# A change to a kernel

A Trainium2 kernel in raw Bass. Each change is traced through the code before it is run; then its result is given, and at the end why.

## The inputs

From the reference program:

~~~python
D_MODEL = 1024
BATCH = 1
SEQ = 512
DEPTH = 1
D_INNER = D_MODEL
M_WIDTH = D_INNER // 2
M_HEADS = 4
M_HEAD_DIM = M_WIDTH // M_HEADS
H_WIDTH = D_INNER - M_WIDTH
H_GROUPS = 8
HYENA_ORDER = 2
N_DIR = 2
CHUNK = 128
FILTER_EMB = 33
FILTER_HIDDEN = 64
N_SIN = 3
DECAY_TARGET = 1e-2
FAST_DECAY_PCT = 0.3
SLOW_DECAY_PCT = 1.5
D_FF = 4 * D_MODEL
N_GATE = 2 * N_DIR * M_HEADS
EPS = 1e-6
OFF_MQ = 0
OFF_MK = OFF_MQ + M_WIDTH
OFF_HV = OFF_MK + M_WIDTH
OFF_HX1 = OFF_HV + H_WIDTH
OFF_HX2 = OFF_HX1 + H_WIDTH
N_CONV = OFF_HX2 + H_WIDTH
OFF_MV = N_CONV
OFF_MO = OFF_MV + M_WIDTH
OFF_GATE = OFF_MO + M_WIDTH
N_IN = OFF_GATE + N_GATE
CHUNK_2 = 64
HEAD_DIM = 64
POOL_WINDOWS = (2, 4, 8, 16)
POOL_WIDTH = D_MODEL // 4
POOL_GROUP = POOL_WIDTH // len(POOL_WINDOWS)
DSA_WIDTH = 3 * D_MODEL // 8
DSA_HEADS = DSA_WIDTH // HEAD_DIM
FOX_WIDTH = 3 * D_MODEL // 8
FOX_HEADS = FOX_WIDTH // HEAD_DIM
MIX_WIDTH = POOL_WIDTH + DSA_WIDTH + FOX_WIDTH
IDX_HEADS = 8
IDX_DIM = 32
def setup_inputs(seed=0):
    out = dict(first_inputs(seed))
    for name, value in second_inputs(seed + 1).items():
        if name != "x":
            out[name + "_2"] = value
    return out
def setup_inputs(seed=0):
    import zlib
    import numpy as np
    out = dict(_drawn_inputs(seed))
    spreads = {}
    factors = {'norm_g_2': 8.0, 'pool_scale_2': 4.036, 'fox_bf_2': 2.813, 'final_g_2': 2.805}
    for name, (base, spread) in spreads.items():
        noise = np.random.default_rng([zlib.crc32(name.encode()), seed]).standard_normal(out[name].shape)
        drawn = base * np.exp(spread * noise) if base else spread * noise
        out[name] = __import__('jax').numpy.asarray(drawn.astype(out[name].dtype))
    for name, factor in factors.items():
        out[name] = (out[name] * factor).astype(out[name].dtype)
    return out
~~~

## The kernel

This version passes the check below. Parts that the changes do not touch are left out, as marked.

~~~python
from contextlib import ExitStack
import numpy as np
import concourse.bass as bass
from concourse import mybir
F32 = mybir.dt.float32
ALU = mybir.AluOpType
ACT = mybir.ActivationFunctionType
AX_X = mybir.AxisListType.X
P = 128
S = 512
NT = S // P
D = 1024
ND = D // P
HALF = D // 2
MH = 4
ND2 = 2 * MH
# ... lines 17 to 45 left out
ROW_MLP_PRE = ROW_MIX_PRE + ND
ROW_MLSTM_W = ROW_MLP_PRE + ND
ROW_HYENA_W = ROW_MLSTM_W + MH
ROW_NORM2 = ROW_HYENA_W + MH
ROW_POOL = ROW_NORM2 + ND
N_ROWS = ROW_POOL + PW // P
NSLOT = 3
def weight_groups():
# ... lines 54 to 59 left out
    return {
# ... lines 61 to 64 left out
        "mk": ("w_in", 512, 512, ch(4, 512)),
        "mv": ("w_in", OFF_MV, 512, tok("mv", 0, 512)),
        "mo": ("w_in", OFF_MO, 512, tok("mo", 0, 512)),
        "out0": ("w_out", 0, 512, tok("mx00", 0, 512)),
        "out1": ("w_out", 512, 512, tok("mx01", 0, 512)),
        "index": ("w_in_2", OFF_IQ, 296, many("iq", IH * ID) + [(("ik", 0), "rep", 256, P)] + tok("iw", 288, IH)),
        "fq": ("w_in_2", OFF_FQ, AW, many("fq", AW)),
        "fk": ("w_in_2", OFF_FK, AW, many("fk", AW)),
        "fg": ("w_in_2", OFF_FG, AW + AH, [(("ff", 0), "ch", AW, AH)] + tok("fg", 0, AW)),
        "fv": ("w_in_2", OFF_FV, AW, tok("fv", 0, AW)),
        "dq": ("w_in_2", OFF_DQ, AW, many("dq", AW)),
        "dk": ("w_in_2", OFF_DK, AW, many("dk", AW)),
        "dv": ("w_in_2", OFF_DV, AW, tok("dv", 0, AW)),
        "dg": ("w_in_2", OFF_DG, AW, tok("dg", 0, AW)),
        "pool": ("w_in_2", 0, 512, many("pv", PW) + many("pg", PW, PW)),
        "fin0": ("w_out_2", 0, 512, tok("fx0", 0, 512)),
        "fin1": ("w_out_2", 512, 512, tok("fx1", 0, 512)),
    }
GROUPS = weight_groups()
GROUP_ORDER = ["hv", "hx1", "hx2", "mq", "mk", "mv", "mo", "out0", "out1", "index", "fq", "fk", "fg", "fv",
               "dq", "dk", "dv", "pool", "dg", "fin0", "fin1"]
CHANNELS = {"out0": [("yT", j) for j in range(ND)],
            "fin0": [("mix_pool", j) for j in range(PW // P)] + [("mT", j) for j in range(6)]}
BETWEEN = {0: "dq", 1: "dk", 3: "dv", 5: "pool", 8: "dg"}
LAG = 2
HEADS = [("f", h) for h in range(AH)] + [("d", h) for h in range(AH)]
def psum_order():
    def group(g):
        return [name for name, *_ in GROUPS[g][3]]
    def turned(lo, hi):
        return [("cvT", n) for n in range(lo, hi)]
    def norm(s):
        return [("nT", s, t, half) for t in range(NT) for half in range(2)]
# ... lines 98 to 113 stand in the diff
    o += norm(2) + group("index")
    o += [("ix", i, h) for i in range(1, NT) for h in range(IH)]
    for g in ("fq", "fk", "fg", "fv"):
        o += group(g)
    for n, (kind, h) in enumerate(HEADS):
        o += scores_of(kind, h)
        if n >= LAG:
            o += values_of(*HEADS[n - LAG])
        if n in BETWEEN:
            o += group(BETWEEN[n])
    for head in HEADS[-LAG:]:
        o += values_of(*head)
    o += [("mix_pool", j) for j in range(PW // P)] + [("mT", j) for j in (3, 4, 5)]
    o += group("fin0") + [("mT", j) for j in (0, 1, 2)] + group("fin1")
    return o
def scores_of(kind, h):
    return ([("nF", h)] if kind == "f" else []) + [(kind + "s", h, i) for i in range(NT)]
def values_of(kind, h):
    return [(kind + "T", h, i) for i in range(NT)] + [(kind + "o", h)]
def bank_table():
    order = psum_order()
    assert len(set(order)) == len(order)
    return {name: (n % 8, n // 8) for n, name in enumerate(order)}
def constants():
    f32 = np.float32
    n = np.concatenate([np.arange(0, S, 2), np.arange(1, S, 2)])
    ang = np.pi * (((2 * np.arange(S // 2)[None, :] + 1) * n[:, None]) % (4 * S)) / (2 * S)
    dft = np.stack([np.cos(ang), np.sin(ang)]).astype(f32)
    bands = (EMB - 1) // 2
# ... lines 143 to 159 left out
    rows[:MH, -2] = 1
    rows[MH:, -1] = 1
# ... lines 162 to 166 left out
def build_program(nc, a, out):
    BANK = bank_table()
    with ExitStack() as ctx:
# ... lines 170 to 175 left out
        xT = sb("xT", [P, ND, S])
# ... lines 177 to 193 left out
        sumsq_m, rstd_m = sb("sumsq_m", [P, MH, NT]), sb("rstd_m", [P, MH, NT])
        gcol = sb("gcol", [P, 4, NT, ND2])
        decay = sb("decay", [P, ND2, NT])
# ... lines 197 to 200 left out
        gate_w = sb("gate_w", [P, ND, 16])
        gate_w2 = sb("gate_w2", [P, ND, GF + ND2])
# ... lines 203 to 208 left out
        main = sb("main", [P, int(main_kb * 256)])
        def at(kb, *shape, parts=P):
            n = int(np.prod(shape))
            o = int(round(kb * 256))
            assert o + n <= main_kb * 256, (kb, shape)
            v = main[0:parts, o:o + n]
            if len(shape) == 2:
                v = v.rearrange("p (a b) -> p a b", b=shape[1])
            if len(shape) == 3:
                v = v.rearrange("p (a b c) -> p a b c", b=shape[1], c=shape[2])
            return v
        spec = [[at(16 * q + 8 * c, NT, S) for c in range(2)] for q in range(2)]
        dft_out = at(32, 2, NF, S)
        dft_in = at(40, 2, NT, S // 2)
        tap_sum = [at(48, NT, S), at(64, NT, S)]
        tap_dif = [at(56, NT, S), at(72, NT, S)]
        sig = [at(48, NT, S), at(56, NT, S), at(64, NT, S)]
        window = at(96, NT, S)
        filt_w4 = at(104, 2 * S * 2, parts=FHID)
        xn_first = at(112.25, NT, D)
        window_b = at(128.25, S)
        zT = at(130.25, S, parts=EMB)
        hidden = at(132.25, S, parts=FHID)
        filt_w = [at(134.25, FHID, parts=EMB), at(134.5, FHID, parts=FHID), at(134.75, FHID, parts=FHID)]
        colrows = at(135, P, parts=N_ROWS)
        frows = at(135.5, FHID, parts=6)
        sin_arg, sin_turn = at(48, S, parts=FHID), at(50, S, parts=FHID)
        taps_b = [at(28 + 2 * n, S) for n in range(2)]
        conv_buf = [at(112.25 + 2 * n, S) for n in range(8)]
        conv = {n: conv_buf[n % 8 if n >= 8 else (n + 4) % 8] for n in range(NCT)}
        wave = [at(128.25 + 2 * n, S) for n in range(4)]
        wave_tmp = [at(76 + 2 * n, S) for n in range(2)]
        qT, kT = at(80, MH, S), at(88, MH, S)
        ktok = at(96, MH, NT, P)
        v1 = at(104, NT, MH * (P + 1)).rearrange("p t (h c) -> p t h c", h=MH)
        o_gate = x[:, 0:2, :].rearrange("p a b -> p (a b)").rearrange("p (t c) -> p t c", t=NT)
        hm = at(0, NT, HALF)
        x_rows = x[0:ND2, 2:4, :].rearrange("p a b -> p (a b)").rearrange("p (t c) -> p t c", c=S)
        r_e, r_lf = (at(72 + 2 * n, S, parts=ND2) for n in range(2))
        r_den, r_in, r_w, r_m = (at(128.25 + 2 * n, S, parts=ND2) for n in range(4))
        r_a, r_b, r_i, r_f = (x_rows[:, n, :] for n in range(4))
        s_mask = [[at(48 + 4 * n + 2 * d, NT, P) for d in range(2)] for n in range(2)]
        wts = [[at(kb + 2 * d, NT, P) for d in range(2)] for kb in (112.25, 32)]
        kw = [[[at(kb + 4 + 1.5 * d + 0.5 * c, P) for c in range(3)] for d in range(2)] for kb in (112.25, 32)]
        state = [[at(kb + 7 + 1.75 * d, 3, P + 1) for d in range(2)] for kb in (112.25, 32)]
        inter = [at(kb + 10.5, NT, P + 1) for kb in (112.25, 32)]
        nd = [at(kb + 12.75, NT, P + 1) for kb in (112.25, 32)]
        sq_h, sq_m = at(16, NT, HALF), at(24, NT, HALF)
        act = at(0, NFF, S)
        mlp_slot = [at(64 + 16 * n, 4096) for n in range(2)]
        xn_mlp = at(96, NT, D)
        mixed = at(112, NT, D)
        relu = [at(128 + 2 * n, S) for n in range(4)]
        iqT, ikT = at(0, 2, S), at(4, S)
        pvT, pgT = at(6, 2, S), at(10, 2, S)
        qkT = {"fq": at(14, 3, S), "fk": at(20, 3, S), "dq": at(26, 3, S), "dk": at(32, 3, S)}
        vtok = {"f": at(38, NT, AW), "d": at(50, NT, AW)}
        gtok = {"f": at(44, NT, AW), "d": at(56, NT, AW)}
        score, work = at(62, 3, S), at(68, 3, S)
        prob = [at(kb, 10 * P) for kb in (74, 79, 110)]
        probT = [at(84 + 5 * n, 10, P) for n in range(2)]
        nf_bc = [at(94 + 2 * n, S) for n in range(2)]
        otok = {"f": at(98, NT, AW), "d": at(104, NT, AW)}
        rdot = [at(112 + 2 * n, S) for n in range(2)]
        f_f, f_a, f_n = (at(116 + 2 * n, S, parts=AH) for n in range(3))
        win = [at(122, S), at(124, S), at(126, S), at(132, S), at(134, S)]
        wik = at(128, ND, P)
        inv_count = at(128, 2, S)
        ps = [ctx.enter_context(nc.psum_tensor(f"bank{n}", [P, 512], F32)) for n in range(8)]
        bank_full = [sem(f"bank_full{n}") for n in range(8)]
        bank_free = [sem(f"bank_free{n}") for n in range(8)]
        slot_loaded = [sem(f"slot_loaded{n}") for n in range(NSLOT)]
        mlp_loaded = [sem(f"mlp_loaded{n}") for n in range(2)]
        (ld_cols, ld_masks, ld_filter, ld_window, ld_dft, ld_rows, ld_gate, ld_fb, ld_mix_post,
         ld_mlp_post, ld_final, ld_pool, ld_count, stored) = (sem("ld_" + n) for n in (
             "cols masks filter window dft rows gate fb mix_post mlp_post final pool count stored").split())
        dve_step, act_step, pool_step = sem("dve_step"), sem("act_step"), sem("pool_step")
        consts_set, v1_ones = sem("consts_set"), sem("v1_ones")
# ... lines 287 to 307 left out
        def full(eng, name):
            b, k = BANK[name]
            eng.wait_ge(bank_full[b], k + 1)
            return ps[b]
        def free(ins, name):
            return ins.then_inc(bank_free[BANK[name][0]], 1)
# ... lines 314 to 333 left out
        def _(sp):
# ... lines 335 to 370 left out
            for kind in range(2):
                for d in range(2):
                    o = (2 * d + kind) * MH
                    sp.dma_start(gbias[d * MH:(d + 1) * MH, kind:kind + 1],
                                 a["b_gates"][o:o + MH].rearrange("(r o) -> r o", o=1)).then_inc(ld_rows, 16)
# ... lines 376 to 385 left out
            sp.wait_ge(gated, MH)
            full(sp, ("bc", MH - 1, 1))
# ... lines 388 to 390 left out
            full(sp, ("yT", MH - 1))
            w_up = a["w_mlp_in"].rearrange("(k p) n -> p k n", p=P)
            first = [BANK[("ff1", f)] for f in range(8)]
            for n in range(2):
                sp.dma_start(mlp_slot[n].rearrange("p (k n) -> p k n", k=ND), w_up[:, :, 512 * n:512 * (n + 1)])\
                  .then_inc(mlp_loaded[n], 16)
            with sp.Fori(1, NFF // 8) as i:
                for n in range(2):
                    b, k = first[4 * n + 3]
                    sp.wait_ge(bank_full[b], k + i)
                    sp.dma_start(mlp_slot[n].rearrange("p (k n) -> p k n", k=ND),
# ... lines 402 to 429 left out
        def _(pe):
# ... lines 431 to 441 left out
            def project(g):
                _, _, _, tiles = GROUPS[g]
                banks = {}
                for half in range(2):
# ... lines 446 to 448 left out
                    for name, kind, c0, n in tiles:
                        if half == 0:
                            banks[name] = tile(name)
                        for kk in range(4):
# ... lines 453 to 462 left out
                            mm = pe.matmul(o, l, r, start=(k == 0), stop=(k == ND - 1))
# ... lines 464 to 503 left out
            for n in (1, 2):
                turn_norm(0, 2 * n - 2)
                turn_norm(0, 2 * n - 1)
                if n == 2:
# ... lines 508 to 510 left out
                    for k in range(ND):
                        mm = pe.matmul(o[0:GF + ND2, :], gate_w2[:, k, :], xT[:, k, :], start=(k == 0), stop=(k == ND - 1))
# ... lines 513 to 550 left out
            def spectrum(q):
                for n in range(8 + 4 * q, 12 + 4 * q):
                    taken(pe, ("cvT", n))
                if q:
                    pe.wait_ge(long_ready, NT)
                for f in range(NF):
                    for c in range(2):
                        for odd in range(2):
                            transform(("US"[c], q, f, odd), c, f, odd, sig[q])
            def back(q):
                pe.wait_ge(spec_ready, NF * (q + 1))
                for t in range(NT):
                    o = tile(("y", q, t))
                    for c in range(2):
                        for f in range(NF):
                            k = f + NF * ((t // NF + c) % 2)
                            mm = pe.matmul(o[:, :], dft_out[:, c, f, t * P:(t + 1) * P], spec[q][1 - c][:, k, :],
                                           start=(c + f == 0), stop=(c == 1 and f == NF - 1))
                    made(mm, ("y", q, t))
            spectrum(0)
            project("mk")
            back(0)
            pe.wait_ge(rows_ready, 1)
            o = tile(("gcol",))
            for n, row in enumerate((r_i, r_a, r_b, r_lf)):
                for c in range(NT):
                    k = (n * NT + c) * ND2
                    mm = pe.transpose(o[:, k:k + ND2], row[:, c * P:(c + 1) * P], ident8)
            made(mm, ("gcol",))
# ... lines 580 to 591 stand in the diff
                    cs = slice(c * P, (c + 1) * P)
                    mm = pe.matmul(o[:, cs], kT[:, h, cs], qT[:, h, cs], start=True, stop=True)
                made(mm, ("s", h))
                for d in range(2):
                    r = d * MH + h
                    made(pe.matmul(tile(("bc", h, d))[:, :], ident8[:, r:r + 1].broadcast_to([ND2, P]), r_f, start=True, stop=True), ("bc", h, d))
                    o = tile(("up", h, d))
                    pe.wait_ge(kw_ready, 2 * h + d + 1)
                    for t in range(NT):
                        taken(pe, ("mv", t))
                    for c in range(3):
                        n = c if d == 0 else NT - 1 - c
                        mm = pe.matmul(o[:, c * (P + 1):(c + 1) * (P + 1)], kw[h % 2][d][c], v1[:, n, h, :], start=True, stop=True)
                    made(mm, ("up", h, d))
            def head_end(h):
                for d in range(2):
                    o = tile(("in", h, d))
                    taken(pe, ("up", h, d))
                    for c in range(1, NT):
                        n = c if d == 0 else NT - 1 - c
                        mm = pe.matmul(o[:, (c - 1) * (P + 1):c * (P + 1)], qT[:, h, n * P:(n + 1) * P], state[h % 2][d][:, c - 1, :],
                                       start=True, stop=True)
                    made(mm, ("in", h, d))
                    pe.wait_ge(p_ready, 2 * h + d + 1)
                    for m in range(2):
                        o = tile(("nd", h, d, m))
                        for j in range(2):
                            n = 2 * m + j
                            mm = pe.matmul(o[:, j * (P + 1):(j + 1) * (P + 1)], wts[h % 2][d][:, n, :], v1[:, n, h, :],
                                           start=True, stop=True)
                        made(mm, ("nd", h, d, m))
            def turn_out(j):
                if j < MH:
                    pe.wait_ge(yn_m_ready, j + 1)
                else:
                    pe.wait_ge(yn_h_ready, NT)
                source = hm if j < MH else sig[2]
                o = tile(("yT", j))
# ... lines 630 to 643 stand in the diff
            head_begin(3)
            head_end(2)
            turn_out(0)
            head_end(3)
            turn_out(1)
            begin_early("out0", (4, 5, 6, 7, 0, 1))
            for j in (2, 3):
                turn_out(j)
            finish_late("out0", (2, 3))
            project("out1")
            for t in range(NT):
                turn_norm(1, t)
            wait_norm(1)
            first = [BANK[("ff1", f)] for f in range(8)]
            at_tile[0] += NFF
            with pe.Fori(0, NFF // 8) as i:
                for j in range(8):
                    b, k = first[j]
                    if j % 4 == 0:
                        pe.wait_ge(mlp_loaded[j // 4], 16 * i + 16)
                    pe.wait_ge(bank_free[b], k + i)
                    w = mlp_slot[j // 4].rearrange("p (k n) -> p k n", k=ND)
                    for k in range(ND):
                        mm = pe.matmul(ps[b][:, :], w[:, k, (j % 4) * P:(j % 4 + 1) * P], xT[:, k, :],
                                       start=(k == 0), stop=(k == ND - 1))
                    mm.then_inc(bank_full[b], 1)
            down = [tile(("ff2", n)) for n in range(2 * NT)]
            for g in range(NFF // 4):
                pe.wait_ge(mlp_loaded[g % 2], 16 * (NFF // 8 + g // 2 + 1))
# ... lines 673 to 764 left out
        def _(ac):
# ... lines 766 to 780 left out
            def normed(s, t):
                _, n, xn = NORMS[s]
                ac.wait_ge(rstd_ready[n], t + 1)
                ac.activation(xn[:, t, :], x[:, t, :], ACT.Copy, scale=rstd[:, n, t:t + 1]).then_inc(xn_ready, 1)
# ... lines 785 to 804 left out
            def take_turned(n):
# ... lines 806 to 808 left out
                free(ac.activation(sig[q][:, :, j * P:(j + 1) * P],
                                   full(ac, name)[:, :].rearrange("p (t c) -> p t c", t=NT), ACT.Copy), name)
# ... lines 811 to 822 left out
            def take_even(o, name):
                free(ac.activation(o, full(ac, name)[:, :], ACT.Copy), name)
            def take_spectrum(q):
                for f in range(NF):
                    if q or f:
                        ac.wait_ge(spec_ready, NF * q + f)
                    for c in range(2):
                        take_even(wave[2 * c], ("US"[c], q, f, 0))
            for q in range(2):
                for c in range(2):
                    for f in range(NF):
                        take_even(spec[q][c][:, f, :], ("K", q, c, f, 0))
            for n in range(12, 16):
                conv_bias(n)
            for n in range(8, 12):
                take_turned(n)
            ac.wait_ge(gate_abs, 1)
            done(ac.activation(r_a, r_a, ACT.Exp, scale=-1.0))
            ac.activation(r_a, r_a, ACT.Ln, bias=one_col[0:ND2, :]).then_inc(softplus_ready, 1)
            for n in range(16, 20):
                conv_bias(n)
            for n in range(12, 16):
                take_turned(n)
            ac.wait_ge(exp_args, 1)
            ac.activation(r_den, r_den, ACT.Exp, scale=-1.0).then_inc(exps_ready, 1)
            ac.activation(r_in, r_in, ACT.Exp).then_inc(exps_ready, 1)
            ac.activation(r_w, r_w, ACT.Exp).then_inc(exps_ready, 1)
            ac.activation(dec8[:, :], dec8[:, :], ACT.Exp).then_inc(exps_ready, 1)
            for n in range(4):
                conv_bias(n)
            for n in range(16, 20):
                take_turned(n)
            take_spectrum(0)
            for n in range(4, 8):
                conv_bias(n)
            for n in range(8):
                taken(ac, ("cv", n))
                if n < 4:
# ... lines 861 to 874 stand in the diff
                    ac.activation(w, w, ACT.Exp).then_inc(wts_ready, 1)
            def head_end(h):
                for d in range(2):
                    name = ("in", h, d)
                    o = full(ac, name)
                    if d or h >= 2:
                        for m in range(2):
                            taken(ac, ("nd", h, 0, m) if d else ("nd", h - 2, 1, m))
                    for c in range(1, NT):
                        n = c if d == 0 else NT - 1 - c
                        i = ac.activation(inter[h % 2][:, n, :], o[:, (c - 1) * (P + 1):c * (P + 1)], ACT.Copy,
                                          scale=gcol[:, 2, n, d * MH + h:d * MH + h + 1])
                    free(i, name)
            def take_out(j):
                name = ("yT", j)
                row = ROW_MLSTM_W + j if j < MH else ROW_HYENA_W + j - MH
                o = full(ac, name)[:, :]
                to = xT[:, j, :]
                if j >= MH:
# ... lines 894 to 907 stand in the diff
            head_begin(3)
            head_end(2)
            take_out(0)
            head_end(3)
            for j in range(1, MH):
                take_out(j)
            for t in range(NT):
                taken(ac, ("mx00", t))
                square(1, 0, t, mixed[:, t, 0:512])
            renew(1, lambda t: [(1, ("mx01", t))])
            first = [BANK[("ff1", f)] for f in range(8)]
            with ac.Fori(0, NFF // 8) as i:
                for j in range(8):
                    b, k = first[j]
                    ac.wait_ge(bank_full[b], i + (k + 1))
                    ac.wait_ge(act_ready, 8 * i + (j + 1))
                    ac.activation(relu[j % 4], ps[b][:, :], ACT.Relu).then_inc(bank_free[b], 1)
            renew(2, lambda t: [(half, ("ff2", 2 * t + half)) for half in range(2)])
            for j in range(2):
                name = ("iq", j)
                free(ac.activation(iqT[:, j, :], full(ac, name)[:, :], ACT.Copy), name)
            name = ("ik", 0)
            free(ac.activation(ikT, full(ac, name)[:, :], ACT.Copy), name)
            n = 0
            for i in range(1, NT):
                for h in range(IH):
                    name = ("ix", i, h)
                    o = full(ac, name)
                    if n >= 2:
                        ac.wait_ge(rdot_used, n - 1)
                    free(ac.activation(rdot[n % 2][:, 0:(i + 1) * P], o[:, 0:(i + 1) * P], ACT.Relu), name)
                    n += 1
            def take(g):
                for name, kind, _, _ in GROUPS[g][3]:
                    o = full(ac, name)
                    what, j = name
                    if what in ("fq", "dq"):
                        i = ac.activation(qkT[what][:, j, :], o[:, :], ACT.Copy, scale=HD ** -0.5)
                    elif what in ("fk", "dk"):
                        i = ac.activation(qkT[what][:, j, :], o[:, :], ACT.Copy)
                    elif what in ("fv", "dv"):
                        i = ac.activation(vtok[what[0]][:, j, :], o[:, 0:AW], ACT.Copy)
                    elif what in ("fg", "dg"):
                        i = ac.activation(gtok[what[0]][:, j, :], o[:, 0:AW], ACT.Silu)
                    elif what == "pv":
                        i = ac.activation(pvT[:, j, :], o[:, :], ACT.Copy)
                    elif what == "pg":
# ... lines 955 to 957 left out
                    free(i, name)
# ... lines 959 to 965 left out
            def forget_rows(n, h):
# ... lines 967 to 969 left out
                free(ac.activation(nf_bc[n % 2], full(ac, name)[:, :], ACT.Copy), name)
# ... lines 971 to 979 left out
            def take_probs(n, kind, h):
                at0 = 0
                for i in range(NT):
# ... lines 983 to 987 left out
                    free(ac.activation(probT[n % 2][:, at0:at0 + i + 1, :],
                                       o[:, 0:(i + 1) * P].rearrange("p (s c) -> p s c", s=i + 1), ACT.Copy), name)
# ... lines 990 to 1000 left out
            for j in (3, 4, 5, 0, 1, 2):
                name = ("mT", j)
                free(ac.activation(xT[:, 2 + j, :], full(ac, name)[:, :], ACT.Copy), name)
# ... lines 1004 to 1008 left out
        def _(ve):
            done = stepper(ve, dve_step)
            def take_norm(s, t):
                row = NORMS[s][0]
                for half in range(2):
                    name = ("nT", s, t, half)
                    weight = scol(row + 4 * half, 4).rearrange("p (d o) -> p d o", o=1).broadcast_to([P, 4, P])
                    free(ve.tensor_tensor(xT[:, 4 * half:4 * half + 4, t * P:(t + 1) * P],
                                          full(ve, name)[:, :].rearrange("p (d n) -> p d n", d=4), weight, ALU.mult), name)
            def sine_arg(n):
                name = ("f", n)
                free(ve.tensor_scalar(sin_arg, full(ve, name)[0:FHID, :], fcol[:, n:n + 1], fcol[:, 3 + n:4 + n],
# ... lines 1021 to 1028 left out
            free(ve.tensor_copy(colv[:, :], full(ve, ("cols",))[:, 0:N_ROWS]), ("cols",))
            free(ve.tensor_copy(fcol[:, :], full(ve, ("fcols",))[0:FHID, 0:6]), ("fcols",))
# ... lines 1031 to 1033 left out
            for n in (1, 2):
                take_norm(0, 2 * n - 2)
                take_norm(0, 2 * n - 1)
                if n == 2:
# ... lines 1038 to 1041 left out
                    free(ve.tensor_scalar(r_f, o[GF:GF + ND2, :], gbias[:, 1:2], None, ALU.add), ("gate",))
                sine_arg(n)
            conv_count = [0]
            def short_conv(lo):
                for n in range(lo, lo + 4):
# ... lines 1047 to 1051 left out
                    free(ve.scalar_tensor_tensor(out=c[:, 0:S - 1], in0=u[:, 1:S], scalar=scol(ROW_CONV_W + 2 * NCT + n),
# ... lines 1053 to 1056 left out
            for q in range(2):
                for t in range(NT):
                    name = ("ft", q, t, 0)
                    free(ve.tensor_tensor(tap_sum[q][:, t, :], full(ve, name)[:, :], window[:, t, :], ALU.mult), name)
# ... lines 1061 to 1064 left out
                    free(ve.tensor_tensor(taps_b[n % 2], full(ve, name)[:, :], w, ALU.mult), name)
                    n += 1
            def add_odd(even, odd, plus, minus, sign):
# ... lines 1068 to 1071 left out
                free(ve.tensor_tensor(plus, plus, o, ALU.add), odd)
# ... lines 1073 to 1076 left out
            def products(q, f):
                n = NF * q + f
                up, um, sp, sm = wave
                for c, (plus, minus) in enumerate(((up, um), (sp, sm))):
# ... lines 1081 to 1088 left out
                    free(ve.tensor_tensor(plus, plus, o, ALU.add), odd)
# ... lines 1090 to 1094 left out
                done(ve.tensor_tensor(wave_tmp[0], up, k1, ALU.mult))
                ve.tensor_tensor(k1, sp, k1, ALU.mult)
                done(ve.tensor_tensor(up, up, k0, ALU.mult))
                ve.tensor_tensor(k0, sp, k0, ALU.mult)
                done(ve.tensor_tensor(k1, k1, up, ALU.add))
# ... lines 1100 to 1106 left out
            def long_conv(q, t):
# ... lines 1108 to 1113 left out
                free(ve.tensor_tensor(z, full(ve, name)[:, :], z, ALU.add), name)
# ... lines 1115 to 1163 left out
            name = ("gcol",)
            free(ve.tensor_copy(gcol[:, :, :, :].rearrange("p a c r -> p (a c r)"),
                                full(ve, name)[:, 0:4 * NT * ND2]), name)
            name = ("decay",)
            free(ve.tensor_copy(decay[:, :, :].rearrange("p r c -> p (r c)"), full(ve, name)[:, 0:ND2 * NT]), name)
            taken(ve, ("gcol",))
            taken(ve, name)
            def head_begin(h):
                name = ("s", h)
                o = full(ve, name)[:, :].rearrange("p (c l) -> p c l", c=NT)
                sm = s_mask[h % 2]
                for d, keep in enumerate((keep_f, keep_b)):
                    i = ve.tensor_tensor(sm[d], o, keep.rearrange("p (o l) -> p o l", o=1).broadcast_to([P, NT, P]), ALU.mult)
                free(i, name)
                for d in range(2):
                    r = d * MH + h
                    name = ("bc", h, d)
                    o = full(ve, name)
                    w = wts[h % 2][d]
                    if h >= 2:
                        full(ve, ("nd", h - 2, d, 1))
                    for c in range(NT):
                        i = ve.tensor_scalar(w[:, c, :], o[:, c * P:(c + 1) * P], gcol[:, 0, c, r:r + 1], 0.0,
                                             ALU.add, ALU.min)
                    free(i, name)
                    name = ("up", h, d)
                    o = full(ve, name)
                    st = state[h % 2][d]
                    if h >= 2:
                        full(ve, ("in", h - 2, d))
                    done(ve.tensor_copy(st[:, 0, :], o[:, 0:P + 1]))
                    done(ve.scalar_tensor_tensor(out=st[:, 1, :], in0=st[:, 0, :], scalar=decay[:, r, 1:2],
                                                 in1=o[:, P + 1:2 * (P + 1)], op0=ALU.mult, op1=ALU.add))
                    free(ve.scalar_tensor_tensor(out=st[:, 2, :], in0=st[:, 1, :], scalar=decay[:, r, 2:3],
                                                 in1=o[:, 2 * (P + 1):3 * (P + 1)], op0=ALU.mult, op1=ALU.add), name)
            def head_end(h):
# ... lines 1200 to 1205 left out
                for d in range(2):
                    r = d * MH + h
                    first_n = 0 if d == 0 else NT - 1
                    taken(ve, ("in", h, d))
                    for m in range(2):
# ... lines 1211 to 1219 left out
                        free(i, name)
                    taken(ve, ("nd", h, d, 0))
                    taken(ve, ("nd", h, d, 1))
                    dn = nd_h[:, :, P:P + 1]
                    q = den[:, 0, :].rearrange("p (c o) -> p c o", o=1)
                    done(ve.scalar_tensor_tensor(out=q, in0=dn, scalar=-1.0, in1=dn, op0=ALU.mult, op1=ALU.max))
                    done(ve.tensor_tensor(q, q, gcol[:, 1, :, r:r + 1], ALU.max))
                    done(ve.reciprocal(den[:, 1, :], den[:, 0, :]))
                    rec = den[:, 1, :].rearrange("p (c o) -> p c o", o=1).broadcast_to([P, NT, P])
                    hs = hm[:, :, h * P:(h + 1) * P]
                    if d == 0:
                        done(ve.tensor_tensor(hs, nd_h[:, :, 0:P], rec, ALU.mult))
                    else:
                        done(ve.tensor_tensor(nd_h[:, :, 0:P], nd_h[:, :, 0:P], rec, ALU.mult))
                        ve.tensor_tensor(hs, hs, nd_h[:, :, 0:P], ALU.add).then_inc(h_ready, 1)
            def hyena_norm():
                ve.wait_ge(sq_h_ready, NT)
                ve.tensor_reduce(sumsq_h[:, :], sq_h.rearrange("p t (g c) -> p (t g) c", g=HG), AX_X, ALU.add)\
                  .then_inc(gsum_h_ready, 1)
                ve.wait_ge(rstd_h_ready, 1)
                for t in range(NT):
                    y = sig[2][:, t, :].rearrange("p (g c) -> p g c", g=HG)
                    r = rstd_h[:, t * HG:(t + 1) * HG].rearrange("p (g o) -> p g o", o=1)
                    ve.tensor_tensor(y, y, r.broadcast_to([P, HG, HALF // HG]), ALU.mult).then_inc(yn_h_ready, 1)
            def mlstm_norm(h):
                ve.wait_ge(sq_m_ready, h + 1)
                ve.tensor_reduce(sumsq_m[:, h, :], sq_m[:, :, h * P:(h + 1) * P], AX_X, ALU.add).then_inc(gsum_m_ready, 1)
                ve.wait_ge(rstd_m_ready, h + 1)
# ... lines 1248 to 1256 stand in the diff
            head_end(0)
            head_begin(2)
            hyena_norm()
            head_end(1)
            head_begin(3)
            mlstm_norm(0)
            head_end(2)
            mlstm_norm(1)
            head_end(3)
            mlstm_norm(2)
            mlstm_norm(3)
            def scale_rows(s, sources, loaded):
                ve.wait_ge(loaded, 16)
                for t in range(NT):
                    ve.wait_ge(rstd_ready[s], t + 1)
                    for half, (source, name) in enumerate(sources(t)):
                        cols = slice(half * 512, (half + 1) * 512)
                        i = ve.scalar_tensor_tensor(out=mixed[:, t, cols], in0=source, scalar=rstd[:, s, t:t + 1],
                                                    in1=row_bc[:, cols], op0=ALU.mult, op1=ALU.mult)
                        if name:
                            free(i, name)
                        else:
                            i.then_inc(mix_ready, 1)
            for t in range(NT):
                name = ("mx00", t)
                free(ve.tensor_copy(mixed[:, t, 0:512], full(ve, name)[:, :]), name)
            scale_rows(1, lambda t: ((mixed[:, t, 0:512], None), (full(ve, ("mx01", t))[:, :], ("mx01", t))), ld_mix_post)
            for t in range(NT):
# ... lines 1285 to 1289 left out
            for t in range(NT):
                name = ("iw", t)
                free(ve.tensor_scalar(iw[:, t, :], full(ve, name)[:, 0:IH], IH ** -0.5, None, ALU.mult), name)
# ... lines 1293 to 1295 left out
            for i in range(1, NT):
                w = (i + 1) * P
                sc = score[:, i - 1, 0:w]
                for h in range(IH):
# ... lines 1300 to 1304 left out
                    else:
                        ins = ve.scalar_tensor_tensor(out=sc, in0=r, scalar=iw[:, i, h:h + 1], in1=sc, op0=ALU.mult, op1=ALU.add)
# ... lines 1307 to 1319 left out
            free(ve.tensor_scalar(f_f, full(ve, name)[0:AH, :], fbias[:, :], None, ALU.add), name)
# ... lines 1321 to 1326 left out
            def maxima(n, kind, h):
# ... lines 1328 to 1335 left out
                for i in range(NT):
# ... lines 1337 to 1344 left out
                    free(ve.tensor_tensor_reduce(prob[n % 3][:, at0 * P:at0 * P + w], full(ve, name)[:, 0:w], bias, 1.0,
# ... lines 1346 to 1350 left out
            def outputs(n, kind, h):
# ... lines 1352 to 1356 left out
                free(ve.tensor_tensor(otok[kind][:, :, h * HD:(h + 1) * HD], o, rec, ALU.mult), name)
# ... lines 1358 to 1363 left out
            for j in range(PW // P):
# ... lines 1365 to 1367 left out
                free(ve.scalar_tensor_tensor(out=xT[:, j, :], in0=o[:, :], scalar=scol(ROW_POOL + j), in1=pgT[:, j, :],
                                             op0=ALU.mult, op1=ALU.mult), name)
            for half in range(2):
                for t in range(NT):
                    name = (f"fx{half}", t)
                    xs = x[:, t, half * 512:(half + 1) * 512]
                    free(ve.tensor_tensor(xs, xs, full(ve, name)[:, :], ALU.add), name)
# ... lines 1375 to 1380 left out
        def _(po):
# ... lines 1382 to 1422 left out
            po.memset(v1[:, :, :, P:P + 1], 1.0).then_inc(v1_ones, 1)
# ... lines 1424 to 1438 left out
                po.wait_ge(ld_fb, 16)
                for t in range(NT):
                    z = sig[q][:, t, :]
                    po.tensor_tensor(z, z, row_bc[:, q * HALF:(q + 1) * HALF], ALU.mult).then_inc(skip_ready, 1)
            def state_keys(h):
                taken(po, ("kt", h))
                taken(po, ("gcol",))
                for d in range(2):
                    if h >= 2:
                        full(po, ("up", h - 2, d))
                    for c in range(3):
                        n = c if d == 0 else NT - 1 - c
                        i = po.tensor_scalar(kw[h % 2][d][c], ktok[:, h, n, :], gcol[:, 3, n, d * MH + h:d * MH + h + 1],
                                             None, ALU.mult)
                    i.then_inc(kw_ready, 1)
            def gate_head(h):
                y, sq = hm[:, :, h * P:(h + 1) * P], sq_m[:, :, h * P:(h + 1) * P]
                po.wait_ge(h_ready, h + 1)
                for t in range(NT):
                    taken(po, ("mo", t))
                po.tensor_tensor(y, y, o_gate[:, :, h * P:(h + 1) * P], ALU.mult).then_inc(gated, 1)
                po.wait_ge(gated, h + 1)
                po.tensor_tensor(sq, y, y, ALU.mult).then_inc(sq_m_ready, 1)
            def head_root(h):
                po.wait_ge(gsum_m_ready, h + 1)
                root(rstd_m[:, h, :], sumsq_m[:, h, :], P, rstd_m_ready)
            for f in range(NF):
                mirror(0, f)
            skip(0)
# ... lines 1468 to 1477 stand in the diff
                po.tensor_tensor(sq_h[:, t, :], sig[2][:, t, :], sig[2][:, t, :], ALU.mult).then_inc(sq_h_ready, 1)
            state_keys(2)
            po.wait_ge(gsum_h_ready, 1)
            root(rstd_h[:, :], sumsq_h[:, :], HALF // HG, rstd_h_ready)
            gate_head(0)
            state_keys(3)
            head_root(0)
            for h in range(1, MH):
                gate_head(h)
                head_root(h)
            add_rows(1, lambda t: NT + t + 1, lambda t, half: taken(po, ("mx01", t)) if half else po.wait_ge(mix_ready, t + 1))
            first = [BANK[("ff1", f)] for f in range(8)]
            for n in range(4):
                po.engine_nop().then_inc(act_ready, 1)
            with po.Fori(0, NFF // 8) as i:
                for j in range(8):
                    b, k = first[j]
                    po.wait_ge(bank_free[b], i + (k + 1))
                    r = relu[j % 4]
                    ins = po.tensor_tensor(act[:, bass.ds(8 * i + j, 1), :], r, r, ALU.mult)
                    ins.then_inc(act_ready, 1)
            add_rows(2, lambda t: 2 * t + 2, lambda t, half: taken(po, ("ff2", 2 * t + half)))
            for half in range(2):
                use = 2 * group_at["index"] + half
                po.wait_ge(slot_loaded[use % NSLOT], 16 * (use // NSLOT + 1))
                src = slots[:, use % NSLOT, :, 256:256 + ID].rearrange("p k (o c) -> p k o c", o=1)
                po.tensor_copy(wik[:, 4 * half:4 * half + 4, :].rearrange("p k (r c) -> p k r c", r=4),
                               src.broadcast_to([P, 4, 4, ID])).then_inc(wik_ready, 1)
            def gate(kind):
# ... lines 1507 to 1544 left out
~~~

## The check

Each version is built for the chip and then run in the instruction-level simulator with its race detector on. The run must end, and the outputs must be finite and agree with the reference within bounds. A version can fail by a data race, a semaphore race, a deadlock, NaN or inf, wrong values, a read of memory that it has not written, or a refusal by the build. The simulator fills memory that was never written with NaN and refuses most reads of bytes that still belong to an earlier tile. The race detector takes semaphore waits and drains, with what follows from them, as order. Queue order serves between TensorE's matmuls and transposes, except in the row-tile case below; on another engine it does not order a compute instruction's write after an earlier compute instruction's read, whatever the distance. It also counts as data races, when nothing orders them, two engines on one PSUM bank and 32-partition quadrant, reads included; two matmuls from different row tiles of one tiling mode into one bank and quadrant; and two Pool instructions in which different Q7 cores both read or both write the same 16 partitions, the cores being counted from each operand's start partition. A wait on an engine's compute instruction covers its earlier compute instructions. Most reads of SBUF or PSUM bytes last written under another tensor's name are refused, padding included.

## Change 1, to the kernel above

~~~diff
--- before.py
+++ after.py
@@ -98,16 +98,16 @@
     def spectrum(q):
         return [(c, q, f, odd) for f in range(NF) for c in "US" for odd in range(2)]
     def begin(h):
-        return [("kt", h), ("s", h)] + [(what, h, d) for d in range(2) for what in ("bc", "up")]
+        return [("s", h)] + [(what, h, d) for d in range(2) for what in ("bc", "up")]
     def end(h):
         return [(what, h, d) + m for d in range(2) for what, m in (("in", ()), ("nd", (0,)), ("nd", (1,)))]
     o = [("cols",), ("fcols",), ("f", 0)] + norm(0)[:4] + [("f", 1)] + norm(0)[4:] + [("gate",), ("f", 2)] + group("hv")
     o += [("ft", q, t, d) for q in range(2) for t in range(NT) for d in range(2)]
     o += [("K", q, c, f, odd) for q in range(2) for c in range(2) for f in range(NF) for odd in range(2)]
     o += group("hx1") + turned(8, 12) + group("hx2") + turned(12, 16) + group("mq") + turned(16, 20)
-    o += spectrum(0) + group("mk") + [("y", 0, t) for t in range(NT)] + [("gcol",), ("decay",)] + group("mv")
-    o += spectrum(1) + begin(0) + group("mo") + [("y", 1, t) for t in range(NT)]
-    o += begin(1) + end(0) + begin(2) + end(1) + [("yT", j) for j in range(MH, ND)]
+    o += spectrum(0) + group("mk") + [("y", 0, t) for t in range(NT)] + [("gcol",), ("decay",), ("kt", 0)] + group("mv")
+    o += begin(0) + spectrum(1) + [("kt", 1)] + group("mo") + [("y", 1, t) for t in range(NT)]
+    o += begin(1) + [("kt", 2)] + end(0) + begin(2) + [("kt", 3)] + end(1) + [("yT", j) for j in range(MH, ND)]
     o += begin(3) + end(2) + [("yT", 0)] + end(3) + [("yT", 1)]
     o += group("out0") + [("yT", 2), ("yT", 3)] + group("out1") + norm(1)
     o += [("ff1", f) for f in range(NFF)] + [("ff2", n) for n in range(2 * NT)]
@@ -580,12 +580,13 @@
             pe.wait_ge(dblk_ready, 1)
             made(pe.matmul(tile(("decay",))[:, 0:ND2 * NT], ones8[:, :], dblk[:, :, :].rearrange("k r c -> k (r c)"),
                            start=True, stop=True), ("decay",))
-            def head_begin(h):
+            def turn_keys(h):
                 o = tile(("kt", h))
                 pe.wait_ge(k_ready, h + 1)
                 for c in range(NT):
                     mm = pe.transpose(o[:, c * P:(c + 1) * P], kT[:, h, c * P:(c + 1) * P], ident)
                 made(mm, ("kt", h))
+            def head_begin(h):
                 o = tile(("s", h))
                 pe.wait_ge(q_ready, h + 1)
                 for c in range(NT):
@@ -630,14 +631,18 @@
                 for t in range(NT):
                     mm = pe.transpose(o[:, t * P:(t + 1) * P], source[:, t, (j % MH) * P:(j % MH + 1) * P], ident)
                 made(mm, ("yT", j))
+            turn_keys(0)
             project("mv")
+            head_begin(0)
             spectrum(1)
-            head_begin(0)
+            turn_keys(1)
             project("mo")
             back(1)
             head_begin(1)
+            turn_keys(2)
             head_end(0)
             head_begin(2)
+            turn_keys(3)
             head_end(1)
             for j in range(MH, ND):
                 turn_out(j)
@@ -861,14 +866,10 @@
                     ac.activation(qT[:, n, :], conv[n], ACT.Silu).then_inc(q_ready, 1)
                 else:
                     ac.activation(kT[:, n - 4, :], conv[n], ACT.Silu).then_inc(k_silu, 1)
-            ac.wait_ge(v1_ones, 1)
-            for t in range(NT):
-                name = ("mv", t)
-                free(ac.activation(v1[:, t, :, 0:P], full(ac, name)[:, :].rearrange("p (h c) -> p h c", h=MH), ACT.Copy), name)
-            take_spectrum(1)
-            def head_begin(h):
+            def take_keys(h):
                 name = ("kt", h)
                 free(ac.activation(ktok[:, h, :, :], full(ac, name)[:, :].rearrange("p (c d) -> p c d", c=NT), ACT.Copy), name)
+            def head_begin(h):
                 for d in range(2):
                     taken(ac, ("bc", h, d))
                     w = wts[h % 2][d]
@@ -894,14 +895,23 @@
                     o = o.rearrange("p (two m) -> p two m", two=2)
                     to = to.rearrange("p (m two) -> p two m", two=2)
                 free(ac.activation(to, o, ACT.Copy, scale=scol(row)), name)
+            take_keys(0)
+            ac.wait_ge(v1_ones, 1)
+            for t in range(NT):
+                name = ("mv", t)
+                free(ac.activation(v1[:, t, :, 0:P], full(ac, name)[:, :].rearrange("p (h c) -> p h c", h=MH), ACT.Copy), name)
             head_begin(0)
+            take_spectrum(1)
+            take_keys(1)
             ac.wait_ge(xn_ready, NT)
             for t in range(NT):
                 name = ("mo", t)
                 free(ac.activation(o_gate[:, t, :], full(ac, name)[:, :], ACT.Sigmoid), name)
             head_begin(1)
+            take_keys(2)
             head_end(0)
             head_begin(2)
+            take_keys(3)
             head_end(1)
             for j in range(MH, ND):
                 take_out(j)
@@ -1248,9 +1258,9 @@
                 y = hm[:, :, h * P:(h + 1) * P]
                 r = rstd_m[:, h, :].rearrange("p (t o) -> p t o", o=1)
                 ve.tensor_tensor(y, y, r.broadcast_to([P, NT, P]), ALU.mult).then_inc(yn_m_ready, 1)
+            head_begin(0)
             for f in range(NF):
                 products(1, f)
-            head_begin(0)
             for t in range(NT):
                 long_conv(1, t)
             head_begin(1)
@@ -1468,10 +1478,10 @@
             for h in range(MH):
                 po.wait_ge(k_silu, h + 1)
                 po.tensor_scalar(kT[:, h, :], kT[:, h, :], P ** -0.5, None, ALU.mult).then_inc(k_ready, 1)
+            state_keys(0)
             for f in range(NF):
                 mirror(1, f)
             skip(1)
-            state_keys(0)
             state_keys(1)
             po.wait_ge(long_ready, 2 * NT)
             for t in range(NT):
~~~

### Trace

**1. The diff, hunk by hunk.**
- `psum_order`: `("kt", h)` leaves `begin`. The new order is gcol, decay, kt0, mv, begin(0), spectrum(1), kt1, mo, y1, begin(1), kt2, end(0), begin(2), kt3, end(1). Bank numbers and use counts shift.
- PE definitions: `turn_keys(h)` is split from `head_begin(h)`. It reads `kT`, writes the kt bank and waits on `k_ready`.
- PE calls: `turn_keys(0)` precedes `project("mv")`, `head_begin(0)` precedes `spectrum(1)`, and `turn_keys(1)` precedes `project("mo")` and `back(1)`. Keys 2 and 3 follow `head_begin(1)` and `head_begin(2)`.
- ACT: `take_keys` is split out. The mv loop and `take_spectrum(1)` move below the definitions, with `head_begin(0)` between them.
- DVE: `head_begin(0)` moves ahead of `products(1, f)`. It writes `s_mask[0]`, `wts[0]` and `state[0]`.
- Pool: `state_keys(0)` moves ahead of `mirror(1)` and `skip(1)`; `state_keys(1)` stays after them. They write `kw[0]` and `kw[1]`.

**2. Does the bank order match every engine's order?** PE allocates kt0, mv, s0, bc/up of head 0, the eight US tiles of q=1, kt1, mo, y1, s1, bc/up of head 1, kt2, end(0), begin(2), kt3, end(1), then yT4 and on. That is the list in `psum_order` name for name. The list still holds each kt name once, so the uniqueness assert holds. ACT drains kt0, mv, in-place exps of head 0, spectrum evens, kt1, mo, exps of head 1, kt2, the `in` tiles of head 0, head 2, kt3, `in` of head 1. DVE drains s0, bc0, up0, spectrum odds, y1, s1 and on. Each engine's own drains follow PE's order.

**3. Is there a cycle through the earlier head 0?** `("up", 0, 0)` waits for `kw_ready` 1 and for all four `mv` banks taken. `kw_ready` comes from `state_keys(0)`, which needs `taken(po, ("kt", 0))` and gcol. ACT's `take_keys(0)` needs only PE's `turn_keys(0)`, which needs `k_ready` 1 from Pool's loop just before `state_keys(0)`. The mv copies need `v1_ones` and the mv tiles, both issued before `up`. ACT's `head_begin(0)` then waits for DVE's bc reads. DVE gets bc(0,1) after PE passes up(0,0), which is now satisfied. `spectrum(1)` waits for `long_ready` NT, which DVE gives in `long_conv(0, t)`, before its head 0 code. For head 1, `kw_ready` 3 comes from Pool after `mirror(1)` and `skip(1)`, and PE has issued `back(1)` by then. No cycle shows.

**4. Are the conv buffers free when DVE writes `wts[0]` earlier?** `conv_buf` n sits at 112.25 + 2n KiB, and for n below 8 `conv[n]` is buffer (n+4)%8. So `wts[0][0]` (112.25 to 114.25) is `conv[4]`, `wts[0][1]` is `conv[5]`, `kw[0]` (116.25 to 119.25) lies in `conv[6]` and `conv[7]`, and `state[0]` from 119.25 runs through `conv[7]` and into `conv[0]` and beyond. ACT's Silu reads them.
- `wts[0][0]` is written after `full(ve, ("bc", 0, 0))`. PE passed `k_ready` 1 in `turn_keys(0)`, hence `k_silu` 1, hence ACT's read of `conv[4]`.
- `wts[0][1]` needs `("bc", 0, 1)`, issued after up(0,0)'s wait on `kw_ready` 1. Pool reached that after `po.wait_ge(k_silu, 4)`, so all eight Silus are done.
- `kw[0]` follows that same `k_silu` wait, and `state[0]` follows up(0,0).

All four regions are ordered.

**5. Is `s_mask[0]` safe over `sig[0]`?** `s_mask[0]` occupies 48 to 52 KiB, inside `sig[0]` (48 to 56). Formerly PE's wait on `long_ready` before s0 ordered `long_conv(0)` ahead of this write; that link is gone. The call to `long_conv(0, t)` is unprinted, but PE's `spectrum(1)` needs its signal and DVE reaches the printed `products(1, f)` afterwards, so it stands before the gcol copy. `taken(ve, ("gcol",))` waits on a DVE instruction, which covers DVE's earlier ones. PE's `spectrum(0)` reads of `sig[0]` came before gcol on PE's queue. This overlap closes.

**6. What does `state_keys(1)` overwrite, and when may it run now?** `kw[1]` is `at(32 + 4 + 1.5 * d + 0.5 * c, P)`: d=0 gives 36, 36.5, 37; d=1 gives 37.5, 38, 38.5. It spans 36 to 39 KiB. `dft_out = at(32, 2, NF, S)` with NF = 2 (from `dft_in`'s 256 columns and the four-block shape of `spec`) is 2·2·512 floats, 8192 bytes, 32 to 40 KiB. Its c=1 half is 36 to 40: f=0 at 36 to 38, f=1 at 38 to 40. The two overlap.

The reader is `back(1)`: `pe.matmul(o[:, :], dft_out[:, c, f, t * P:(t + 1) * P], ...)`, for t = 0 to 3, c = 0 and 1, f = 0 and 1. For t=0, c=1, f=0 it reads 36 to 36.5, exactly the bytes of `kw[1][0][0]`. For t=3, c=1, f=0 it reads 37.5 to 38, the bytes of `kw[1][1][0]`. For t=1, c=1, f=1 it reads 38.5 to 39, the bytes of `kw[1][1][2]`.

**7. Does any wait place those writes after `back(1)`?** For h=1, `state_keys` waits on `taken(po, ("kt", 1))` and `taken(po, ("gcol",))`; the `if h >= 2` wait is skipped. Before the change kt1 was transposed inside PE's `head_begin(1)`, after `back(1)`, so the bank's release implied that `back(1)` had read `dft_out`. Now PE runs `spectrum(1)`, `turn_keys(1)`, `project("mo")`, `back(1)`. ACT's `take_keys(1)` directly follows `take_spectrum(1)`, so kt1 can be taken before PE issues any of `back(1)`.

On Pool, `mirror(1, f)` and `skip(1)` stand ahead. Their opening waits are partly unprinted. The printed part of `skip` multiplies `sig[q]` in place, and `long_conv` then adds the y bank to that `z`, so `skip(1)` prepares an input for the step after `back(1)`; nothing printed makes it wait for y1. `po.wait_ge(long_ready, 2 * NT)`, which would cover `back(1)`, comes only after `state_keys(1)`. `mirror` works on the spectra that `back(1)` consumes, so it too comes earlier.

Pool's writes at 36 to 39 KiB and PE's reads of the same bytes are therefore unordered. The Trainium skill's architecture page says engines run in parallel and synchronise only through semaphores, so nothing else separates them.

**8. Remaining places.** `kw[0]` for head 2 waits on `full(po, ("up", 0, d))`. `wts[1]` (32 to 36) and `state[1]` are written by DVE after s1 and bc1, which PE issues after `back(1)`, and after DVE's own y1 drains; those stay ordered. `ktok` at 96 to 104 gets one head slice per `take_keys`, with no new overlap in the printed code. No operand changes its form, so the build sees nothing new.

**9. Weighing.** The lost order between `back(1)`'s `dft_out` reads and `kw[1]`'s writes is the one fault found. Wrong values could follow where Pool overtakes PE, since the DFT matrix would then hold keys, but the race detector flags the unordered pair first. The doubt left is the unprinted opening of `skip` and `mirror`. The forecast is a data race in SBUF between Pool and TensorE.

Verdict before the run: it fails with a data race (chance of passing: 5 in 100).

### Result

The version failed with a data race.

~~~text
RaceCondition: Single-core race (core 0)
READ(main) without proper synchronization with prior op WRITE(main) which is Pool instruction #80, but this READ is only synchronized with Pool instructions through #75.
Prior Instruction I-5541 :  PL TensorScalarPtr wait:S[bank_free2]>=12 out=[dt.float32@main_set+9216:[[34880, 128], [1, 128]]] in=[dt.float32@main_set+25088:[[34880, 128], [1, 128]], dt.float32@gcol_set+97:[[128, 128], [1, 1]]] op0=AluOpType.mult reverse0=False op1=AluOpType.bypass reverse1=False apply_transpose=False is_tensor_scalar_addr=False is_scalar_tensor_tensor=False is_tensor_tensor_scan=False negate_second_output=False 
Current Instruction I-874 :  PE Matmult out=[dt.float32@bank3_set:[[512, 128], [1, 512]]] in=[dt.float32@main_set+5120:[[34880, 128], [1, 512]], dt.float32@main_set+9216:[[34880, 128], [1, 128]]] start_tensor_calc=False stop_tensor_calc=False tile_size=(128, 128) tile_position=(0, 0) 
~~~

## Trying a fix

Steps 6 and 7 found it: offset 9216 is 36 KiB, `kw[1][0][0]` for Pool's write and `dft_out` at c=1, f=0, t=0 for PE's read into bank3, `("y", 1, 0)`. Pool's `bank_free2` >= 12 is only gcol's release. One repair is to put `state_keys(1)` after all of `back(1)`; waiting for the last y tile does so.

~~~diff
--- before.py
+++ after.py
@@ -1483,4 +1483,5 @@
                 mirror(1, f)
             skip(1)
+            full(po, ("y", 1, NT - 1))
             state_keys(1)
             po.wait_ge(long_ready, 2 * NT)
~~~

The last matmul of `back(1)` fills `("y", 1, 3)`, and its signal covers every earlier `dft_out` read on PE. The new wait stands after `mirror(1)`, `skip(1)` and `state_keys(0)`, so `back(1)` needs nothing that Pool issues after it, and head 1's `up` comes later on PE. The bank count comes from the table, and later increments follow on PE. What remains is a second race behind the first, most likely around the earlier head 0 and unprinted lines. Chance of passing: 88 in 100.

The patched version passed the check.

The pass confirms that `full(po, ("y", 1, NT - 1))` orders `state_keys(1)` after `back(1)` and that no second race follows; the patched version was not run on a chip. This cures the fault. It gives up the overlap of head 1's key scaling with `back(1)`; `turn_keys(1)` stays early. Another place to mend, not run, is to put `turn_keys(1)` and its entry in `psum_order` behind `back(1)` again, and ACT's `take_keys(1)` behind its `mo` drains, so that ACT does not wait for `kt1` while PE needs the `mo` banks. That takes back a part of the change.

## Why change 1 failed

Different engines need a semaphore between conflicting accesses; the rule stands in the Trainium skill's architecture page. In the passing kernel the transpose of head 1's keys followed `back(1)` on PE, so the release of its bank also covered the reads of `dft_out`. A chip could be harmed, since `back(1)` may multiply by keys instead of DFT entries; not run.

The trace in hindsight. Steps 6 and 7 decided it, and their addresses recount exactly. In step 3 the clause "PE has issued `back(1)` by then" holds of PE's own wait for `kw_ready` 3, which stands in `head_begin(1)` behind `back(1)`. It does not hold of Pool's writes, which nothing ordered after `back(1)` in the failing version, as step 7 saw.

Step 7 rested on unprinted openings of `skip` and `mirror`, and guessed what `mirror` does; step 5 rested on the unprinted call of `long_conv(0, t)`. The message settles the doubt in step 9, and the patched version supplies the wait that step 7 found missing.

To carry over. When a producer is moved earlier on one engine's queue, list every buffer whose reuse relied on that producer's release coming late, and check the addresses its waiters write against readers still to come.
